# A change to a kernel

A Trainium2 kernel in raw Bass. Each change is traced through the code before it is run; then its result is given, and at the end why.

## The inputs

From the reference program:

~~~python
D_MODEL = 2048
BATCH = 1
SEQ = 256
DEPTH = 1
GRID_W = 64
CTX_LEN = 256
N_MOD = 6
RMS_EPS = 1e-6
RWKV_HEAD = 64
RWKV_DIM = D_MODEL
RWKV_HEADS = RWKV_DIM // RWKV_HEAD
N_DIR = 2
DECAY_LORA = 96
ICLR_LORA = 96
GATE_LORA = 256
LNX_EPS = 64e-5
GMLP_DIM = D_MODEL // 2
CHUNK = 128
GMLP_GROUPS = 8
GMLP_GROUP_CH = GMLP_DIM // GMLP_GROUPS
LN_EPS = 1e-5
D_FF = 5632
OFF_K = RWKV_DIM
OFF_V = 2 * RWKV_DIM
OFF_DEC = 3 * RWKV_DIM
OFF_ICLR = OFF_DEC + N_DIR * DECAY_LORA
OFF_GATE = OFF_ICLR + N_DIR * ICLR_LORA
RWKV_COLS = OFF_GATE + GATE_LORA
OFF_GATES = RWKV_COLS + 2 * GMLP_DIM
IN_COLS = OFF_GATES + 2 * D_MODEL
kernel_name = "hybrid_rwkv7_chunkmlp_convffn_dit_layer"
~~~

The reference program's inputs, by name, type and shape:

~~~text
x: float32 [1, 256, 2048]
c: float32 [1, 2048]
ctx: float32 [1, 256, 2048]
c_ctx: float32 [2048]
w_mod: float32 [1, 2048, 12288]
b_mod: float32 [1, 12288]
g_pre1: float32 [1, 2048]
g_post1: float32 [1, 2048]
g_pre2: float32 [1, 2048]
g_post2: float32 [1, 2048]
w_in: float32 [1, 2048, 12928]
conv_rwkv: float32 [1, 3, 6784]
w0: float32 [1, 2, 2048]
w_decay_up: float32 [1, 2, 96, 2048]
a0: float32 [1, 2, 2048]
w_iclr_up: float32 [1, 2, 96, 2048]
w_gate_up: float32 [1, 256, 2048]
k_k: float32 [1, 2048]
k_a: float32 [1, 2048]
r_k: float32 [1, 32, 64]
lnx_g: float32 [1, 2048]
lnx_b: float32 [1, 2048]
ln_v_g: float32 [1, 1024]
ln_v_b: float32 [1, 1024]
w_spatial: float32 [1, 8, 128, 128]
b_spatial: float32 [1, 8, 128]
w_proj_a: float32 [1, 2048, 2048]
w_proj_b: float32 [1, 1024, 2048]
w_out: float32 [1, 2048, 2048]
w_up: float32 [1, 2048, 11264]
conv_ffn: float32 [1, 3, 3, 11264]
w_down: float32 [1, 5632, 2048]
~~~

## The kernel

This version passes the check below. Parts that the changes do not touch are left out, as marked.

~~~python
from contextlib import ExitStack
import numpy as np
import concourse.bass as bass
from concourse import mybir
F32 = mybir.dt.float32
F32R = mybir.dt.float32r
ALU = mybir.AluOpType
ACT = mybir.ActivationFunctionType
P = 128
D = 2048
KT = D // P
T = 256
TT = 512
HEAD = 64
C = 64
NCH = TT // C
# ... lines 17 to 21 left out
FF = 5632
FT = FF // P
GRID = 64
ROWS = T // GRID
NMOD = 6 * KT
REG = KT * P
LEVELS = 6
DECAY_C = float(np.exp(-0.5))
# ... lines 30 to 36 stand in the diff
KK_MIN = 1e-24
LN_SHIFT = 20
PK, PR, PV, PW0, PA0, PKK, PKA, PRK, PLG, PLB, PHW0, PHA0, PHKA, POKA = 0, 3, 6, 9, 11, 13, 14, 15, 16, 17, 18, 20, 22, 23
NPAR = 18
NPARX = 24
PHASES = [("mod", (8, 8, 8, 8)), ("lora", (2, 2, 1, 1)), ("pair", (PAIRS, PAIRS, PAIRS, 4 * PAIRS)),
          ("gv", (2, 2, 2, 2)), ("gu", (2, 2, 2, 2)), ("merge", (KT,) * 4), ("out", (4,) * 4),
          ("up", (FT // 2,) * 4), ("down", (KT,) * 4)]
SPLIT = {"gu": 0, "merge": GG, "out": GG + 4 * KT, "up": GG + 5 * KT, "down": GG + 5 * KT + 2 * FT}
POOL_COLS = 4 * P
def width(phase, r):
    if phase == "down":
        return FT // 4 * P
# ... lines 50 to 57 left out
def layer_kernel(nc, io):
    ctx = ExitStack()
    with ctx:
        def sb(name, *shape):
            return ctx.enter_context(nc.sbuf_tensor(name, list(shape), F32))
        def bank(name):
            return ctx.enter_context(nc.psum_tensor(name, [P, 512], F32))
        def sem(name):
            return ctx.enter_context(nc.semaphore(name))
        at_ring = (nc.sbuf_base + 31) // 32 * 32
        ring = sb("ring", P, 4, REG)
        at_hT = nc.sbuf_base
        hT = sb("hT", P, KT, TT)
        at_arena = nc.sbuf_base
        arena = sb("arena", P, ARENA)
        def rounded(name, base, offset, *shape):
            return nc.alloc_sbuf_tensor_at(name, [P, *shape], F32R, offset=base + 4 * offset)
        ident = sb("ident", P, P)
        ones = sb("ones", P, P)
        blk = sb("blk", P, P)
        score_mask = sb("score_mask", P, 2, P)
        off_mask = sb("off_mask", P, 2, LEVELS, C)
        eye2 = sb("eye2", P, C)
        scan_mask = sb("scan_mask", P, TT)
        modT = sb("modT", P, NMOD, 2)
        bmod = sb("bmod", P, NMOD)
        gains = sb("gains", P, 4, KT)
        scal = sb("scal", P, 8)
        cvec = sb("cvec", P, KT, 2)
        csil = sb("csil", P, KT, 2)
        csilp = sb("csilp", P, KT, QUAD)
        part_sum = sb("part_sum", P, 2)
        params = sb("params", P, PAIRS, NPAR)
        paramx = sb("paramx", P, PAIRS, NPARX)
        par_a = sb("par_a", P, NPARX)
        par_ak = sb("par_ak", P, NPARX)
        par_v = sb("par_v", P, NPARX)
        par_vk = sb("par_vk", P, NPARX)
        par_vo = sb("par_vo", P, NPARX)
# ... lines 97 to 102 stand in the diff
            v = arena[:, top[0]:top[0] + n]
            top[0] += n
            assert top[0] <= ARENA, top
            if len(shape) == 1:
                return v
            names = "abcd"[:len(shape)]
            return v.rearrange("p (" + " ".join(names) + ") -> p " + " ".join(names),
                               **{k: s for k, s in zip(names, shape)})
        lora_act = view(4, TT)
        gate_act = view(2, T)
        lora_w = view(6, P)
        kx, rx, vx, kkx = view(TT), view(T), view(TT), view(TT)
        eN = [view(TT) for _ in range(2)]
        kk2, kkn = eN[0], eN[1]
        ew = [view(TT) for _ in range(2)]
        ea = [view(TT) for _ in range(2)]
        cumP = [view(TT) for _ in range(2)]
# ... lines 120 to 123 left out
        kdir = [view(TT) for _ in range(2)]
        X = [view(NCH, 2, C) for _ in range(2)]
        KRn = [view(NCH, 2, C) for _ in range(2)]
        KR = [view(NCH, 2, C) for _ in range(2)]
        SC = [[view(NCH, 2, C) for _ in range(2)] for _ in range(2)]
# ... lines 129 to 135 stand in the diff
        bon = view(T)
        yd = [view(T) for _ in range(2)]
        mod_sb = arena[:, top[0] - 2 * T:top[0]].rearrange("p (a b) -> p a b", b=P)
        rhs_sb = [view(C) for _ in range(2)]
        ST = [[view(HEAD) for _ in range(2)] for _ in range(2)]
        STw = [view(HEAD) for _ in range(2)]
        ra, rb, rc, yr_out = view(T), view(T), view(T), view(T)
        x_sq = arena[:, 8192:8192 + KT * TT].rearrange("p (a b) -> p a b", a=KT)
        def at(offset, *shape):
            top[0] = offset
            return view(*shape)
        xT = at(0, KT, T)
        yg_lo = at(GG * T, GG, T)
        w_hi = at(KT * T, 2, REG)
        FFA = KT * T + 2 * REG
        vg = at(FFA, 2, G)
# ... lines 152 to 157 left out
        ug = [view(T) for _ in range(2)]
        vcur = [view(2, P) for _ in range(2)]
        ssp = [view(T) for _ in range(2)]
        assert top[0] <= FFA + 2 * KT * T
        m_lo = at(FFA + KT * T, KT, T)
        sq = view(KT, T)
        yr = at(FFA + 3 * KT * T, KT, T)
        top[0] += KT * T
        sga, sgb = view(T), view(T)
# ... lines 167 to 175 stand in the diff
        mixT = hT[:, :, 0:T]
        x_out = w_hi.rearrange("p a b -> p (a b)").rearrange("p (a b) -> p a b", a=KT)
        h2_lo = hT[:, :, 0:T]
        w_hi_r = rounded("w_hi_r", at_arena, KT * T, 2, REG)
# ... lines 180 to 187 left out
        ff_hi_r = rounded("ff_hi_r", at_arena, FFA, FT, T)
        ff_lo_r = rounded("ff_lo_r", at_arena, FFA + FT * T, FT, T)
        hT_r = rounded("hT_r", at_hT, 0, KT, TT)
        h_lo_r = hT_r[:, :, T:TT]
        h2_lo_r, h2_hi_r = hT_r[:, :, 0:T], hT_r[:, :, T:TT]
# ... lines 193 to 196 left out
        Q = [bank(f"Q{n}") for n in range(4)]
        loaded = [sem(f"region{r}_loaded") for r in range(4)]
        used = [sem(f"region{r}_used") for r in range(4)]
        consts_ld = sem("consts_loaded")
        x_ld = sem("x_loaded")
        seen = sem("waits_seen")
# ... lines 203 to 241 left out
        yr_stored = sem("rwkv_out_stored")
        yr_free = sem("rwkv_out_buffer_free")
        yr_ld = sem("rwkv_out_reloaded")
        xt_sb = sem("token_major_copied")
# ... lines 246 to 251 stand in the diff
        zz_ps = [sem(f"inverse_z_done{d}") for d in range(2)]
        rhs_ps = [sem(f"rhs_done{d}") for d in range(2)]
        rhs_cp = [sem(f"rhs_copied{d}") for d in range(2)]
        u_ps = [sem(f"u_done{d}") for d in range(2)]
# ... lines 256 to 311 left out
        def chunks(v):
            return v.rearrange("p (c t) -> p c t", t=C)
        class Steps:
            def __init__(self, eng, s):
                self.eng, self.sem, self.base, self.n, self.seen = eng, s, 0, 0, 0
                self.fixed = 0
            def tick(self, ins):
                ins.then_inc(self.sem, 1)
                self.n += 1
                return self.n
            def need(self, n):
                if n > self.seen:
                    self.eng.wait_ge(self.sem, self.base + n)
                    self.seen = n
            def enter(self, i, per):
                self.fixed += self.n
                self.base = i * per + self.fixed
                self.n = self.seen = 0
                self.per = per
            def straight(self):
                self.fixed += self.n
                self.base = self.fixed
                self.n = self.seen = 0
            def leave(self, passes):
# ... lines 336 to 338 left out
                self.n = self.seen = 0
        def lora_cols(n):
            return TT if n < 4 else T
        def lora_tile(n):
            return lora_act[0:LORA, n] if n < 4 else gate_act[:, n - 4]
# ... lines 344 to 349 stand in the diff
            return v[:, :, None].to_broadcast([P, v.shape[-1], n])
        block = ctx.enter_context(nc.Block())
        @block.sync
        def _(sp):
            def load(r, phase, k, i, per, src):
                sp.wait_ge(used[r], i * per + (loads_before(phase)[r] + k + 1))
                n = src.shape[-1] if len(src.shape) == 2 else None
                p = src.shape[0]
                sp.dma_start(ring[0:p, r, 0:n], src).then_inc(loaded[r], 16)
            sp.dma_start(cvec[:], io["cvec"]).then_inc(consts_ld, 16)
            for t, name in ((ident, "ident"), (ones, "ones"), (blk, "blk"), (score_mask, "score_mask"),
                            (off_mask, "off_mask"), (eye2, "eye2"), (scan_mask, "scan_mask"), (bmod, "bmod"),
                            (gains, "gains"), (params, "params"), (conv_lora, "conv_lora"), (scal, "scal"),
                            (part_sum, "part_sum")):
                sp.dma_start(t[:], io[name]).then_inc(consts_ld, 16)
# ... lines 365 to 409 left out
            sp.dma_start(conv_all, io["conv_ffn"]).then_inc(cw_ld, 16)
# ... lines 411 to 434 left out
        def _(pe):
            mm = nc.tensor.matmul
# ... lines 437 to 440 left out
            def small():
                pe.sem_inc(seen, 1)
            for r in range(4):
                pe.sem_inc(used[r], 1)
            pe.sem_inc(proj_ps, 1)
            pe.sem_inc(pair_done, 1)
            pe.sem_inc(rs_rdy, 1)
            pe.sem_inc(kr_cp, 4)
            pe.sem_inc(yr_free, 1)
# ... lines 450 to 464 left out
            pe.wait_ge(consts_ld, 16 * NCONST)
            pe.wait_ge(csil_rdy, 1)
            pe.sem_inc(mod_cp, 1)
            pe.sem_inc(mod_rdy, 1)
            pe.sem_inc(mod_sum, 1)
            def mod_four(i):
# ... lines 471 to 474 left out
                pe.sem_inc(seen, 1)
# ... lines 476 to 498 left out
            pe.sem_inc(pb_free[0], 1)
            pe.sem_inc(pb_free[1], 1)
# ... lines 501 to 510 left out
            def item(p, n):
# ... lines 512 to 514 left out
                if n == SSQ:
                    pe.wait_ge(kksq_rdy, p + 1)
                    mm(PB[SSQ % 2][:, :], blk[:, :], kk2, start=True, stop=True).then_inc(proj_ps, 1)
# ... lines 518 to 521 left out
            def gv_part(h, bank, lo, hi):
                for x in range(lo, hi):
# ... lines 524 to 527 left out
                    last = mm(bank[n][:, :], hT[:, kt, n * P:(n + 1) * P], ring[:, r, (kt % 4) * 512:(kt % 4 + 1) * 512],
# ... lines 529 to 538 left out
            def body(i, more):
# ... lines 540 to 542 left out
                for ch in range(NCH):
                    for h in range(2):
                        hr = slice(64 * h, 64 * h + 64)
                        last = mm(CH[0][hr, ch * C:(ch + 1) * C], vx[:, ch * C:(ch + 1) * C], ident[:, hr],
# ... lines 547 to 549 left out
                mm(CH[1][:, 0:T], blk[:, :], rc, start=True, stop=True)
                for k in range(2):
                    last = mm(CH[1][:, T:2 * T], lora_w[:, 4 + k, :], gate_act[:, k], start=(k == 0), stop=(k == 1))
                last.then_inc(gb_ps, 1)
                pe.wait_ge(rs_rdy, i + 1)
                for d in range(2):
# ... lines 556 to 559 left out
                    for s in range(2):
                        for c in range(4):
                            for h in range(2):
                                rows = slice(64 * h, 64 * h + 64)
                                ch = 4 * s + c
                                if s == 0:
                                    last = mm(Q[h][:, c * P:(c + 1) * P], X[d][rows, ch], KRn[d][rows, ch],
                                              start=True, stop=True)
                                else:
                                    last = mm(Q[2 + h][:, c * C:(c + 1) * C], X[d][rows, ch], KRn[d][rows, ch, 0],
# ... lines 570 to 575 left out
                    for s in range(2):
                        pe.wait_ge(sc_sb, i * 4 + 2 * d + s + 1)
                        for c in range(4):
                            ch = 4 * s + c
                            last = nc.tensor.transpose(Q[2 * s + 1][:, c * P:(c + 1) * P], X[d][:, ch], ident[:, :])
                        last.then_inc(xt_ps, 1)
                    for ch in range(NCH):
                        for h in range(2):
                            rows, orow = slice(64 * h, 64 * h + 64), slice(64 - 64 * h, 128 - 64 * h)
                            last = mm(Q[0][orow, ch * C:(ch + 1) * C], KRn[d][rows, ch, 0], X[d][rows, ch, 1 - h],
# ... lines 586 to 588 left out
                        project(i + 1, 1, *((10, 12), (14, KT))[d])
                    else:
                        gv_part(0, PB, *((4, 6), (8, 10))[d])
                pe.wait_ge(xt_sb, i * 4 + 4)
# ... lines 593 to 606 stand in the diff
                        between(i + 1, 3 * lv)
                    else:
                        behind_last(3 * lv)
                    for d in range(2):
# ... lines 611 to 625 stand in the diff
                            region(3, "pair", lv - 1, i, 4)
                            mod_tile(3, CH[1], lv - 1)
                        if more >= 1:
                            between(i + 1, 3 * lv + 1 + d)
                        else:
                            behind_last(3 * lv + 1 + d)
# ... lines 632 to 634 left out
                for s in range(NCH):
                    if more >= 1 and 1 <= s <= 6:
                        project(i + 1, 2, s + 9, s + 10)
                    for d in range(2):
                        ch = chunk_at(d, s)
                        if s:
                            pe.wait_ge(st_sb[d], i * 7 + s)
                        else:
                            pe.wait_ge(z_rdy[d], i * LEVELS + LEVELS)
                        small()
                        for h in range(2):
                            rows, orow = slice(64 * h, 64 * h + 64), slice(64 - 64 * h, 128 - 64 * h)
                            last = mm(CH[d][orow, 0:C], SC[d][h][rows, ch, 0], VU[d][rows, ch, h],
                                      start=True, stop=(s == 0))
                            if s:
                                last = mm(CH[d][orow, 0:C], KR[d][rows, ch, 0], ST[d][s % 2][rows, :],
# ... lines 651 to 658 left out
                    for d in range(2):
                        ch = chunk_at(d, s)
                        pe.wait_ge(rhs_cp[d], i * NCH + s + 1)
                        small()
                        for h in range(2):
                            hr = slice(64 - 64 * h, 128 - 64 * h)
                            last = mm(CH[d][hr, C:2 * C], ZU[d][hr, ch], rhs_sb[d][hr, :], start=True, stop=True)
# ... lines 666 to 668 left out
                    for d in range(2):
                        ch = chunk_at(d, s)
                        for h in range(2):
                            pe.wait_ge(u_sb[d][h], i * NCH + s + 1)
                        if s < NCH - 1:
                            for h in range(2):
                                last = mm(CH[d][64 * h:64 * h + 64, 2 * C:3 * C], XT[d][:, ch, 64 * h:64 * h + 64],
                                          VU[d][:, ch, h], start=True, stop=True)
                            last.then_inc(st_ps[d], 1)
                    for d in range(2):
                        ch = chunk_at(d, s)
                        if s >= 4:
                            if s > 4:
                                pe.wait_ge(y_sb[d], i * 4 + s - 4)
                            for h in range(2):
                                rows = slice(64 * h, 64 * h + 64)
                                mm(Q[2 * d][rows, 0:C], VU[d][:, ch, h], SC[d][h][:, ch, 1], start=True, stop=False)
                            for h in range(2):
                                rows = slice(64 * h, 64 * h + 64)
                                last = mm(Q[2 * d][rows, 0:C], ST[d][s % 2][rows, :], KR[d][rows, ch, 1],
# ... lines 689 to 693 left out
                mm(Q[0][:, 0:T], blk[:, :], ra, start=True, stop=True).then_inc(mean_ps, 1)
# ... lines 695 to 697 left out
                mm(Q[1][:, 0:T], blk[:, :], rb, start=True, stop=True).then_inc(var_ps, 1)
# ... lines 699 to 721 left out
            pe.sem_inc(yg_rdy, 2)
            pe.sem_inc(gs_ps, 2)
# ... lines 724 to 740 left out
            pe.sem_inc(me_act, 2)
            pe.sem_inc(m_rdy, 1)
# ... lines 743 to 758 left out
            pe.sem_inc(o_sb, 4)
# ... lines 760 to 763 left out
            def out_four(i, first):
                for r in range(4):
# ... lines 766 to 772 left out
                    if r or not first:
                        pe.wait_ge(o_sb, i * 4 + r + 4)
                        add_square(sq[:, bass.ds(i * 4 + r - 1, 1), :].rearrange("p a b -> p (a b)"),
                                   first=first and r == 1)
# ... lines 777 to 784 left out
            pe.sem_inc(up_cv, 2)
            pe.sem_inc(ff_rdy, 2)
# ... lines 787 to 799 left out
            pe.sem_inc(dn_sb, 2)
            def down_two(i, first):
                for q in range(2):
                    pe.wait_ge(dn_sb, i * 2 + q + 1)
                    for r in range(4):
                        split_tile("down", i * 2 + q, r)
                        if first and q == 0:
                            pe.wait_ge(pool_lo, GG + KT + (r + 1) * (FT // 4))
# ... lines 808 to 820 left out
        def _(act):
# ... lines 822 to 830 left out
            act.wait_ge(consts_ld, 16 * NCONST)
# ... lines 832 to 857 left out
            def centre(p, n, par):
                product(n, "pair", 0, p, 1)
                c = (PK, PR, PV)[n]
                f((kx, rx, vx)[n], PB[SLOT[n] % 2][:, 0:T if n == 1 else TT], ACT.Identity, scale=par[:, c + 1:c + 2]).then_inc(cv_mid, 1)
# ... lines 862 to 890 left out
            def body(i, more):
# ... lines 892 to 895 left out
                for h in range(2):
                    hr = slice(64 * h, 64 * h + 64)
# ... lines 898 to 913 left out
                for s in range(NCH):
# ... lines 915 to 919 left out
                    if s >= 4:
                        for d in range(2):
                            ch = chunk_at(d, s)
                            act.wait_ge(y_ps[d], i * 4 + s - 3)
                            f(yd[d][:, ch * C:(ch + 1) * C], Q[2 * d][:, 0:C], ACT.Copy).then_inc(y_sb[d], 1)
# ... lines 925 to 995 left out
            def out_four(i):
                for r in range(4):
                    highs("out", i, r, 4, "up")
                    product(r, "out", 0, i, 1)
                    to = bass.ds(i * 4 + r, 1)
                    f(mixT[:, to, :].rearrange("p a b -> p (a b)"), four[r][:, 0:T], ACT.Copy)
                    f(sq[:, to, :].rearrange("p a b -> p (a b)"), four[r][:, 0:T], ACT.Square).then_inc(o_sb, 1)
# ... lines 1003 to 1017 left out
            def up_four(i, first=False):
# ... lines 1019 to 1021 left out
                for r in range(4):
# ... lines 1023 to 1027 left out
                    f(cv[r], four[r][:, 0:T], ACT.Identity, scale=convw_a[:, r, 4:5]).then_inc(up_mid, 1)
# ... lines 1029 to 1042 left out
            def down_one(i, q, last=False):
                for r in range(4):
                    if r < 2 or not last:
                        k, to = (q, r + 2) if r < 2 else (q + 1, r - 2)
                        act.wait_ge(loaded[to], i * 32 + 16 * (loads_before("down")[to] + k + 1))
                        act.wait_ge(used[r], i * 2 + (loads_before("down")[r] + q + 2))
                        f(w_hi_r[:, r % 2, 0:FT // 4 * P], ring[:, to, 0:FT // 4 * P], ACT.Copy).then_inc(hi_rdy, 1)
                product(3, "down", q, i, 2)
                f(mixT[:, bass.ds(i * 2 + q, 1), :].rearrange("p a b -> p (a b)"), Q[2 + q][:, 0:T], ACT.Copy)
                f(sqd[q], Q[2 + q][:, 0:T], ACT.Square).then_inc(dn_sb, 1)
# ... lines 1053 to 1059 left out
        def _(dve):
            V = Steps(dve, dve_step)
            tt, ts, stt = nc.vector.tensor_tensor, nc.vector.tensor_scalar, nc.vector.scalar_tensor_tensor
            def product(r, phase, k, i, per):
                dve.wait_ge(used[r], product_count(r, phase, k, i, per))
            def flow(*ins):
                for x in ins:
                    V.need(V.tick(x))
            dve.wait_ge(consts_ld, 16 * NCONST)
# ... lines 1069 to 1077 left out
            tt(csilp[:, :, 0:2], csil[:], cvec[:], ALU.mult).then_inc(csil_rdy, 1)
# ... lines 1079 to 1118 left out
            def times(out, x, y):
                return tt(out, chunks(x), chunks(y), ALU.mult)
            def inputs(p, n):
                if n == 0:
                    ts(kkx, kx, par(PKK), None, ALU.mult).then_inc(kk0_rdy, 1)
                if n in (1, 3):
                    d = n // 2
                    dve.wait_ge(pb_free[d], item_count(p, (W0, W1)[d]))
                    flow(ts(ew[d], ew[d], 0.5, 0.5, ALU.mult, ALU.add))
                    flow(nc.vector.tensor_tensor_scan(cumP[d], scan_mask[:, :], ew[d], 0.0, ALU.mult, ALU.add))
# ... lines 1129 to 1131 left out
                if n in (2, 4):
                    d = n // 2 - 1
                    tt(ew[d], cumP[d], ew[d], ALU.subtract).then_inc(cum_rdy, 1)
                    dve.wait_ge(pb_free[1 - d], item_count(p, (A0, A1)[d]))
                    m = V.tick(ts(kdir[d], ea[d], par(PHKA), par(POKA), ALU.mult, ALU.add))
                    V.tick(ts(ea[d], ea[d], 0.5, 0.5, ALU.mult, ALU.add))
                    V.need(m)
                    V.tick(tt(kdir[d], kdir[d], kx, ALU.mult))
                if n == 5:
                    V.need(V.n)
                    flow(tt(rc, kdir[0][:, 0:T], kdir[1][:, 0:T], ALU.add))
                    stt(rc, rc, par(PRK), rx, ALU.mult, ALU.mult).then_inc(rc_rdy, 1)
                    dve.wait_ge(kkr_rdy, p + 1)
                    tt(kkx, kkx, kkn, ALU.mult).then_inc(kk_rdy, 1)
                if n == 6:
                    dve.wait_ge(kk_rdy, p + 1)
                    V.tick(tt(ea[0], ea[0], kkx, ALU.mult))
                    V.tick(tt(ea[1], ea[1], kkx, ALU.mult))
                    dve.wait_ge(kr_cp, p * 4 + 4)
                if n in (7, 9):
                    d = n // 2 - 3
                    dve.wait_ge(exp_rdy, p * 2 + d + 1)
                    V.tick(times(KRn[d][:, :, 0], kkx, eEx[d]))
                    V.tick(times(KRn[d][:, 0:LCH, 1], rx, eIn[d][:, 0:T]))
                if n in (8, 9):
                    d = n - 8
                    V.need(V.n)
                    for h in range(2):
                        rows = slice(64 * h, 64 * h + 64)
                        V.tick(times(X[d][rows, :, h], kdir[d][rows, :], eN[d][rows, :]))
                        last = times(X[d][rows, :, 1 - h], ea[d][rows, :], eN[d][rows, :])
                        if h == 0:
                            V.tick(last)
                    last.then_inc(x_rdy, 1)
            def body(i, more):
# ... lines 1167 to 1170 left out
                V.tick(nc.vector.tensor_copy(wc[:], wcn[:]))
                dve.wait_ge(gb_ps, i + 1)
                tt(bon, CH[1][:, 0:T], vx[:, 0:T], ALU.mult).then_inc(bonv_rdy, 1)
                for d in range(2):
                    for s in range(2):
                        dve.wait_ge(sc_ps, i * 4 + 2 * d + s + 1)
                        for h in range(2):
                            if s == 0:
                                last = tt(SC[d][h][:, 0:LCH].rearrange("p c a t -> p c (a t)"),
                                          Q[h][:, :].rearrange("p (c n) -> p c n", c=LCH),
                                          wide(score_mask[:, d, :], LCH), ALU.mult)
                            else:
                                last = tt(SC[d][h][:, LCH:NCH, 0], chunks(Q[2 + h][:, 0:T]),
                                          wide(score_mask[:, d, 0:C], LCH), ALU.mult)
                            if h == 0:
# ... lines 1186 to 1216 stand in the diff
                for s in range(NCH):
                    dve.wait_ge(rhs_ps[0], i * NCH + s + 1)
                    nc.vector.tensor_copy(rhs_sb[0], CH[0][:, 0:C]).then_inc(rhs_cp[0], 1)
                    if s == 1:
# ... lines 1221 to 1224 left out
                    if 0 < s < NCH - 1:
                        for d in range(2):
                            dve.wait_ge(st_sb[d], i * 7 + s)
                            w = V.tick(ts(STw[d], ST[d][s % 2], decay[d], None, ALU.mult))
# ... lines 1229 to 1245 left out
                tt(ra, yd[0], yd[1], ALU.add).then_inc(ysum_rdy, 1)
# ... lines 1247 to 1252 left out
                flow(tt(ra, ra, rb, ALU.mult))
                flow(ts(ra, ra, par_vo[:, PLG:PLG + 1], par_vo[:, PLB:PLB + 1], ALU.mult, ALU.add))
                dve.wait_ge(bonv_rdy, i + 1)
                flow(tt(ra, ra, bon, ALU.add))
# ... lines 1257 to 1262 stand in the diff
            dve.wait_ge(pb_free[0], item_count(0, K_))
            dve.wait_ge(pb_free[1], item_count(0, R_))
            for n in range(10):
                inputs(0, n)
# ... lines 1267 to 1278 left out
            tt(h_lo_r, hT[:, :, 0:T], as_f32(h_hi_r[:, :, :]), ALU.subtract).then_inc(hl_rdy, 1)
            def low(phase, i, r):
                if phase == "merge" and r % 4 == 0:
# ... lines 1282 to 1284 left out
                    flow(nc.vector.tensor_copy(w_hi_r[:, 0, REG // 2:], ring[:, 0, REG // 2:]))
                dve.wait_ge(hi_rdy, split_count(phase, i, r))
                r, n = r % 4, width(phase, r % 4) - (POOL_COLS if phase == "up" else 0)
                tt(w_lo_r[:, r, 0:n], ring[:, r, 0:n], as_f32(w_hi_r[:, r % 2, 0:n]), ALU.subtract).then_inc(lo_rdy, 1)
# ... lines 1289 to 1297 left out
            for n in range(2):
                for h in range(2):
                    m = V.tick(nc.vector.bn_stats(bn[:, n, h, :], vg[:, n, h * 512:(h + 1) * 512]))
# ... lines 1301 to 1304 left out
            for n in range(2):
                flow(ts(vg[:, n], vg[:, n], mv[:, n, 0:1], vrs[:, n:n + 1], ALU.subtract, ALU.mult))
            dve.wait_ge(late_ld, 48)
            for i in range(2):
                for r in range(4):
                    to = slice((i * 4 + r) * P, (i * 4 + r + 1) * P)
                    dve.wait_ge(gs_ps, i * 4 + r + 1)
                    flow(tt(vcur[r % 2], vg[:, :, to], vrow[:, 0, to][:, None, :].to_broadcast([P, 2, P]), ALU.mult))
                    tt(vcur[r % 2], vcur[r % 2], vrow[:, 1, to][:, None, :].to_broadcast([P, 2, P]),
# ... lines 1314 to 1316 left out
                    flow(tt(ssp[r % 2].rearrange("p (a b) -> p a b", a=2),
                            CH[r % 2][:, 0:T].rearrange("p (a b) -> p a b", a=2),
                            bsp[:, i * 4 + r:i * 4 + r + 1, :].to_broadcast([P, 2, P]), ALU.add))
                    dve.wait_ge(gu_act, i * 4 + r + 1)
                    tt(yg_lo[:, i * 4 + r, :], ssp[r % 2], ug[r % 2], ALU.mult).then_inc(yg_rdy, 1)
                    if (i, r) == (0, 1):
                        dve.wait_ge(yrh_rdy, 1)
                        tt(yr_lo_r[:, :, :], yr, as_f32(yr_hi_r[:, :, :]), ALU.subtract).then_inc(yrl_rdy, 1)
            def merge_four(i):
                for r in range(4):
                    lows("merge", i, r, KT, "out")
                    if r >= 2:
# ... lines 1329 to 1331 left out
                        m = V.tick(tt(o, g, Q[r][:, 0:T], ALU.mult))
                V.need(m)
                tt(m_lo[:, bass.ds(i, 1), :].rearrange("p a b -> p (a b)"), mta, mtb, ALU.add).then_inc(m_rdy, 1)
# ... lines 1335 to 1345 left out
            def normed_residual(n, gain, at, out, done):
# ... lines 1347 to 1349 left out
                for kt in range(KT + 1):
                    if kt < KT:
                        m[kt] = V.tick(stt(mixT[:, kt, :], mixT[:, kt, :], gcol[:, kt, 0:1], rstd[:, 0:T], ALU.mult, ALU.mult))
                    if kt:
                        V.need(m[kt - 1])
                        tt(out[:, kt - 1, :], xT[:, kt - 1, :], mixT[:, kt - 1, :], ALU.add).then_inc(done, 1)
# ... lines 1356 to 1359 left out
            for kt in range(KT + 2):
                if kt < KT:
                    stt(h2_lo[:, kt, :], xT[:, kt, :], gcol[:, kt, 1:2], rstd[:, 0:T], ALU.mult, ALU.mult).then_inc(h2_raw, 1)
                if kt >= 2:
                    dve.wait_ge(h2h_rdy, kt - 1)
                    stt(h2_lo_r[:, kt - 2], h2_lo[:, kt - 2], modT[:, 3 * KT + kt - 2, 0:1], as_f32(h2_hi_r[:, kt - 2]),
                        ALU.add, ALU.subtract).then_inc(h_rdy, 1)
# ... lines 1367 to 1369 left out
            def taps(i, j, half, prev):
                if half == 0:
                    dve.wait_ge(up_mid, i * 4 + 2 * j + 2)
                for n in range(4 * half, 4 * half + 4):
                    a, b = side[n]
                    for q in range(2):
                        r = 2 * j + q
                        orow, irow = slice(max(0, -a), ROWS - max(0, a)), slice(max(0, a), ROWS - max(0, -a))
                        ocol, icol = slice(max(0, -b), GRID - max(0, b)), slice(max(0, b), GRID - max(0, -b))
# ... lines 1379 to 1381 left out
                        last = stt(grid(cv[r])[:, orow, ocol], grid(four[r][:, 0:T])[:, irow, icol],
                                   convw_v[:, r, w:w + 1], grid(cv[r])[:, orow, ocol], ALU.mult, ALU.add)
                        if (n, q) != (7, 1):
                            prev[q] = V.tick(last)
# ... lines 1386 to 1388 left out
            def gated(i, j):
                dve.wait_ge(up_act, i * 2 + j + 1)
                tt(ff_lo[:, bass.ds(i * 2 + j, 1), :].rearrange("p a b -> p (a b)"), sil[j], cv[2 * j + 1],
                   ALU.mult).then_inc(ff_rdy, 1)
            def up_four(i, carry):
# ... lines 1394 to 1396 left out
                lows("up", i, 0, FT // 2, "down")
                if carry is not None:
                    dve.wait_ge(up_cv, i * 2 + 2)
                V.need(V.tick(nc.vector.tensor_copy(convw_v, conv_all[:, bass.ds(i, 1)].rearrange("p a m n -> p (a m) n"))))
                prev = taps(i, 0, 0, [0, 0])
                lows("up", i, 1, FT // 2, "down")
# ... lines 1403 to 1405 left out
                lows("up", i, 2, FT // 2, "down")
                prev = taps(i, 1, 0, [0, 0])
                lows("up", i, 3, FT // 2, "down")
# ... lines 1409 to 1414 left out
            with dve.Fori(1, FT // 2 - 1) as i:
                V.enter(i - 1, 31)
                up_four(i, [0, 0])
            V.leave(FT // 2 - 2)
            prev = up_four(FT // 2 - 1, [0, 0])
            taps(FT // 2 - 1, 1, 1, prev)
            gated(FT // 2 - 1, 1)
            def low_down(i, k):
                dve.wait_ge(hi_rdy, i * 8 + (SPLIT["down"] + k + 3))
                r, n = (k + 2) % 4, FT // 4 * P
                tt(w_lo_r[:, r, 0:n], ring[:, r, 0:n], as_f32(w_hi_r[:, r % 2, 0:n]), ALU.subtract).then_inc(lo_rdy, 1)
            with dve.Fori(0, KT // 2 - 1) as i:
                for k in range(8):
                    low_down(i, k)
            for k in range(6):
                low_down(KT // 2 - 1, k)
# ... lines 1431 to 1438 stand in the diff
                    nc.gpsimd.tensor_copy(KR[d][:, 0:LCH], KRn[d][:, 0:LCH]).then_inc(kr_cp, 1)
                    nc.gpsimd.tensor_copy(KR[d][:, LCH:NCH, 0], KRn[d][:, LCH:NCH, 0]).then_inc(kr_cp, 1)
                pool.wait_ge(vt_sb, i + 1)
                pool.wait_ge(kr_cp, i * 4 + 8)
                pool.sem_inc(seen, 1)
# ... lines 1444 to 1446 left out
                pool.sem_inc(seen, 1)
                pool.dma_start(io["yr"][:, bass.ds(i, 1), :].rearrange("p a b -> p (a b)"), yr_out).then_inc(yr_stored, 16)
                pool.wait_ge(yr_stored, i * 16 + 16)
                pool.sem_inc(yr_free, 1)
            def split(ready, count, lo, hi_r, lo_r, i, n):
                lo, hi_r, lo_r = (one(v, i) for v in (lo, hi_r, lo_r))
                pool.wait_ge(ready, count)
                pool.sem_inc(seen, 1)
                nc.gpsimd.tensor_copy(hi_r, lo).then_inc(pool_hi, 1)
                pool.wait_ge(pool_hi, n)
                pool.sem_inc(seen, 1)
                nc.gpsimd.tensor_tensor(lo_r, lo, as_f32(hi_r), ALU.subtract).then_inc(pool_lo, 1)
# ... lines 1459 to 1464 left out
            def up_four(i, first):
                for r in range(4):
                    pool.wait_ge(hi_rdy, split_count("up", i, r))
                    pool.sem_inc(seen, 1)
                    nc.gpsimd.tensor_tensor(w_lo_r[:, r, REG - POOL_COLS:], ring[:, r, REG - POOL_COLS:],
                                            as_f32(w_hi_r[:, r % 2, REG - POOL_COLS:]), ALU.subtract).then_inc(up_lo, 1)
                    if r % 2 and not first:
# ... lines 1472 to 1475 left out
            with pool.Fori(1, FT // 2) as i:
                up_four(i, False)
            ff_split(FT - 2)
            ff_split(FT - 1)
def tiles(w):
    k, n = w.shape
    return w.reshape(k // P, P, n // P, P).transpose(2, 1, 0, 3).reshape(n // P, P, -1)
def columns(v):
    v = v.reshape(v.shape[:-1] + (-1, P))
    return np.moveaxis(v, -1, 0)
def masks():
    s, t = np.arange(C)[:, None], np.arange(C)[None, :]
    two = lambda m: np.concatenate([m, m], axis=0)
    score = np.stack([np.concatenate([two(s < t), two(s <= t)], 1), np.concatenate([two(s > t), two(s >= t)], 1)], 1)
    off = np.zeros((P, 2, LEVELS, C), bool)
    for lv in range(LEVELS):
        b = 1 << lv
        near = (s // (2 * b) == t // (2 * b)) & (s // b != t // b)
        off[:, 0, lv] = two(near & (s < t))
        off[:, 1, lv] = two(near & (s > t))
    scan = np.ones((P, TT), bool)
    scan[:, ::C] = False
    return {"score_mask": score, "off_mask": off, "eye2": two(s == t), "scan_mask": scan,
            "part_sum": np.eye(QUAD)[np.arange(P) % QUAD][:, :2], "ident": np.eye(P), "ones": np.ones((P, P)),
            "blk": np.kron(np.eye(2), np.ones((HEAD, HEAD)))}
def host_layout(a):
# ... lines 1502 to 1509 left out
    t["xT_all"] = x.T.reshape(KT, P, TT).transpose(1, 0, 2)
# ... lines 1511 to 1541 left out
    u = tiles(a["w_up"][0]).reshape(2, FT, P, REG)
    t["w_up"] = u.transpose(1, 0, 2, 3).reshape(2 * FT, P, REG)
    cf = a["conv_ffn"][0].reshape(9, 2, FT // 2, 2, P)
    t["conv_ffn"] = cf.transpose(4, 2, 3, 1, 0).reshape(P, FT // 2, 4, 9)
    dn = a["w_down"][0].reshape(4, FT // 4, P, KT, P)
    t["w_down"] = dn.transpose(3, 0, 2, 1, 4).reshape(4 * KT, P, -1)
    scal = np.zeros((P, 8))
    scal[:, :4] = [RMS_EPS, LN_EPS, LNX_EPS, 0.5 * LN_SHIFT * np.log(2.0)]
    t["scal"] = scal
    t.update(masks())
    return {k: np.ascontiguousarray(v, dtype=np.float32) for k, v in t.items()}
# ... lines 1553 to 1559 stand in the diff
    io["yr"] = nc.dram_tensor("yr_scratch", (P, KT, T), F32).ap()
    layer_kernel(nc, io)
    r = run_bass_kernel_spmd(nc, [{k + "_dram": v for k, v in arrays.items()}], core_ids=[0])
    out = r.results[0]["out_dram"]
    return out.transpose(1, 0, 2).reshape(D, T).T.reshape(1, T, D)
~~~

## The check

Each version is built for the chip and then run in the instruction-level simulator with its race detector on. The run must end, and the outputs must be finite and agree with the reference within bounds. A version can fail by a data race, a semaphore race, a deadlock, NaN or inf, wrong values, a read of memory that it has not written, or a refusal by the build. The simulator fills memory that was never written with NaN and refuses most reads of bytes that still belong to an earlier tile.

## Change 1, to the kernel above

~~~diff
--- before.py
+++ after.py
@@ -30,7 +30,7 @@
 NCONST = 14
 QUAD = P // 4
 BODY_STEPS = 65
-ARENA = 32100
+ARENA = 30720
 RMS_EPS = 1e-6
 LNX_EPS = 64e-5
 LN_EPS = 1e-5
@@ -97,6 +97,11 @@
         conv_lora = sb("conv_lora", P, 6, 3)
         rstd = sb("rstd", P, TT)
         gcol = sb("gcol", P, KT, 2)
+        tuz = sb("tuz", P, 2 * (LEVELS - 2) * TT + 2 * T)
+        def tuz_view(n, *shape):
+            d, lv = n // LEVELS, n % LEVELS
+            at = d * (LEVELS - 2) * TT + lv * TT if lv < LEVELS - 2 else 2 * (LEVELS - 2) * TT + d * T
+            return tuz[:, at:at + shape[0] * shape[1]].rearrange("p (a b) -> p a b", a=shape[0])
         top = [0]
         def view(*shape):
             n = int(np.prod(shape))
@@ -129,7 +134,9 @@
         NL = [view(NCH, C) for _ in range(2)]
         ZU = [view(NCH, C) for _ in range(2)]
         ZL = [view(NCH, C) for _ in range(2)]
-        TU = [view(NCH, C) for _ in range(2)]
+        TU = [[tuz_view(d * LEVELS + lv, NCH, C) for lv in range(LEVELS - 2)] + [tuz_view(d * LEVELS + LEVELS - 2, NCH, C // 2)]
+              for d in range(2)]
+        tu_last = [TU[d][LEVELS - 2] for d in range(2)]
         XT = [view(NCH, P) for _ in range(2)]
         VU = [view(NCH, 2, C) for _ in range(2)]
         gT = view(T)
@@ -167,9 +174,9 @@
         mta, mtb = view(T), view(T)
         assert top[0] <= FFA + 2 * FT * T
         ff_lo = at(FFA + FT * T, FT, T)
-        conv_all = view(FT // 2, 4, 9)
-        convw_a, convw_v = view(4, 9), view(4, 9)
-        sqd = [view(T) for _ in range(2)]
+        conv_all = tuz[:, 0:36 * FT // 2].rearrange("p (a b c) -> p a b c", b=4, c=9)
+        convw_a, convw_v = (tuz[:, 1024 + 36 * n:1060 + 36 * n].rearrange("p (a b) -> p a b", a=4) for n in range(2))
+        sqd = [tuz[:, 1100 + n * T:1100 + (n + 1) * T] for n in range(2)]
         off_flat = off_mask[:].rearrange("p a b c -> p (a b c)")
         cv = [off_flat[:, n * T:(n + 1) * T] for n in range(3)] + [scan_mask[:, 0:T]]
         sil = [scan_mask[:, T:2 * T], score_mask[:].rearrange("p a b -> p (a b)")]
@@ -246,6 +253,7 @@
         vt_ps = sem("v_token_major_done")
         vt_sb = sem("v_token_major_copied")
         vt_all = sem("v_token_major_both")
+        eye_rdy = sem("inverse_unit_columns_ready")
         z_rdy = [sem(f"inverse_ready{d}") for d in range(2)]
         tu_ps = [sem(f"inverse_t_done{d}") for d in range(2)]
         tu_sb = [sem(f"inverse_t_masked{d}") for d in range(2)]
@@ -344,6 +352,15 @@
         four = [PB[0], PB[1], CH[0], CH[1]]
         def chunk_at(d, s):
             return (s + 4) % NCH if d == 0 else NCH - 1 - s
+        def part(v, b, odd):
+            names = "p n two b" if len(v.shape) == 2 else "p c n two b"
+            w = v.rearrange(("p " if len(v.shape) == 2 else "p c ") + "(n two b) -> " + names, two=2, b=b)
+            return w[:, :, odd, :] if len(v.shape) == 2 else w[:, :, :, odd, :]
+        def packed(v, b):
+            return v[:, 0:T].rearrange("p (c n b) -> p c n b", c=NCH, b=b)
+        def spread(v, b):
+            return v[:, None, :, :].to_broadcast([v.shape[0], NCH, C // 2 // b, b])
+        U_ODD, L_ODD = (1, 0), (0, 1)
         def wide(v, n):
             return v[:, None, :].to_broadcast([P, n, v.shape[-1]])
         def deep(v, n):
@@ -593,14 +610,17 @@
                 pe.wait_ge(nl_sb, i * 2 + 2)
                 pe.wait_ge(bonv_rdy, i + 1)
                 pe.wait_ge(g_rdy, i + 1)
+                pe.wait_ge(eye_rdy, i * 4 + 4)
                 for lv in range(LEVELS - 1):
+                    b = 2 << lv
                     for d in range(2):
                         pe.wait_ge(z_rdy[d], i * LEVELS + lv + 1)
                         small()
                         for ch in range(NCH):
+                            to = slice(ch * C // 2, (ch + 1) * C // 2)
                             for h in range(2):
                                 hr = slice(64 - 64 * h, 128 - 64 * h)
-                                last = mm(Q[2 * d][hr, ch * C:(ch + 1) * C], NL[d][hr, ch], ZU[d][hr, ch],
+                                last = mm(Q[2 * d][hr, to], NL[d][hr, ch], part(ZU[d][hr, ch], b, U_ODD[d]),
                                           start=True, stop=True)
                         last.then_inc(tu_ps[d], 1)
                     if more >= 1:
@@ -611,15 +631,18 @@
                         pe.wait_ge(tu_sb[d], i * (LEVELS - 1) + lv + 1)
                         small()
                         for ch in range(NCH):
+                            to = slice(ch * C // 2, (ch + 1) * C // 2)
                             for h in range(2):
                                 hr = slice(64 - 64 * h, 128 - 64 * h)
-                                last = mm(Q[2 * d + 1][hr, ch * C:(ch + 1) * C], ZL[d][hr, ch], TU[d][hr, ch],
-                                          start=True, stop=True)
+                                t = TU[d][lv][hr, ch]
+                                last = mm(Q[2 * d + 1][hr, to], ZL[d][hr, ch],
+                                          part(t, b, U_ODD[d]) if lv < LEVELS - 2 else t, start=True, stop=True)
                         if lv < LEVELS - 2:
                             for ch in range(NCH):
+                                to = slice(ch * C // 2, (ch + 1) * C // 2)
                                 for h in range(2):
                                     hr = slice(64 - 64 * h, 128 - 64 * h)
-                                    last = mm(Q[2 * d][hr, ch * C:(ch + 1) * C], TU[d][hr, ch], ZL[d][hr, ch],
+                                    last = mm(Q[2 * d][hr, to], TU[d][lv][hr, ch], part(ZL[d][hr, ch], b, L_ODD[d]),
                                               start=True, stop=True)
                         last.then_inc(zz_ps[d], 1)
                         if lv and d == 1:
@@ -1186,31 +1209,39 @@
                                 V.tick(last)
                         last.then_inc(sc_sb, 1)
                     dve.wait_ge(sc_sb, i * 4 + 2 * d + 2)
+                    first = tu_last[d].rearrange("p c (n b) -> p c n b", b=1)
                     for h in range(2):
                         hr = slice(64 - 64 * h, 128 - 64 * h)
-                        m = V.tick(tt(TU[d][hr], SC[d][h][hr, :, 0],
-                                      off_mask[hr, d, 0, :][:, None, :].to_broadcast([64, NCH, C]), ALU.mult))
+                        m = V.tick(tt(first[hr], part(SC[d][h][hr, :, 0], 1, U_ODD[d]),
+                                      spread(part(off_mask[hr, d, 0, :], 1, U_ODD[d]), 1), ALU.mult))
                     V.need(m)
-                    flow(tt(ZU[d], wide(eye2[:, :], NCH), TU[d], ALU.subtract))
+                    flow(tt(part(ZU[d], 1, U_ODD[d]), spread(part(eye2[:, :], 1, U_ODD[d]), 1), first, ALU.subtract))
                     dve.wait_ge(nl_ps, i * 2 + d + 1)
                     tt(NL[d], chunks(Q[0][:, :]), wide(score_mask[:, 1 - d, 0:C], NCH), ALU.mult).then_inc(nl_sb, 1)
                     dve.wait_ge(nl_sb, i * 2 + d + 1)
-                    flow(tt(TU[d], NL[d], wide(off_mask[:, 1 - d, 0, :], NCH), ALU.mult))
-                    tt(ZL[d], wide(eye2[:, :], NCH), TU[d], ALU.subtract).then_inc(z_rdy[d], 1)
+                    flow(tt(first, part(NL[d], 1, L_ODD[d]), spread(part(off_mask[:, 1 - d, 0, :], 1, L_ODD[d]), 1), ALU.mult))
+                    tt(part(ZL[d], 1, L_ODD[d]), spread(part(eye2[:, :], 1, L_ODD[d]), 1), first,
+                       ALU.subtract).then_inc(z_rdy[d], 1)
                 if more >= 1:
                     outer(i + 1, 1, par_v)
+                dve.wait_ge(eye_rdy, i * 4 + 4)
                 for lv in range(LEVELS - 1):
+                    b = 2 << lv
                     for d in range(2):
                         dve.wait_ge(tu_ps[d], i * (LEVELS - 1) + lv + 1)
-                        tt(TU[d], chunks(Q[2 * d][:, :]), wide(off_mask[:, d, lv + 1, :], NCH), ALU.mult).then_inc(tu_sb[d], 1)
+                        to = part(TU[d][lv], b, U_ODD[d]) if lv < LEVELS - 2 else packed(tu_last[d].rearrange("p c t -> p (c t)"), b)
+                        tt(to, packed(Q[2 * d], b), spread(part(off_mask[:, d, lv + 1, :], b, U_ODD[d]), b),
+                           ALU.mult).then_inc(tu_sb[d], 1)
                     if more >= 1:
                         inputs(i + 1, 2 * lv)
                     for d in range(2):
                         dve.wait_ge(zz_ps[d], i * (LEVELS - 1) + lv + 1)
-                        last = tt(ZU[d], ZU[d], chunks(Q[2 * d + 1][:, :]), ALU.subtract)
+                        z = part(ZU[d], b, U_ODD[d])
+                        last = tt(z, z, packed(Q[2 * d + 1], b), ALU.subtract)
                         if lv < LEVELS - 2:
                             V.tick(last)
-                            last = tt(ZL[d], ZL[d], chunks(Q[2 * d][:, :]), ALU.subtract)
+                            z = part(ZL[d], b, L_ODD[d])
+                            last = tt(z, z, packed(Q[2 * d], b), ALU.subtract)
                         last.then_inc(z_rdy[d], 1)
                     if more >= 1:
                         inputs(i + 1, 2 * lv + 1)
@@ -1257,6 +1288,7 @@
                 dve.wait_ge(g_rdy, i + 1)
                 dve.wait_ge(yr_free, i + 1)
                 tt(yr_out, ra, gT, ALU.mult).then_inc(pair_done, 1)
+            flow(nc.vector.memset(tuz[:], 0.0))
             fetch(par_v, 0)
             outer(0, 0, par_v)
             outer(0, 1, par_v)
@@ -1431,8 +1463,14 @@
             normed_residual(4, 3, 5 * KT, x_out, out_rdy)
         @block.gpsimd
         def _(pool):
+            pool.wait_ge(consts_ld, 16 * NCONST)
+            pool.sem_inc(seen, 1)
             with pool.Fori(0, PAIRS) as i:
                 pool.wait_ge(pair_done, i + 1)
+                pool.sem_inc(seen, 1)
+                for d in range(2):
+                    for z, odd in ((ZU[d], L_ODD[d]), (ZL[d], U_ODD[d])):
+                        nc.gpsimd.tensor_copy(part(z, 1, odd), spread(part(eye2[:, :], 1, odd), 1)).then_inc(eye_rdy, 1)
                 pool.wait_ge(x_rdy, i * 2 + 2)
                 pool.sem_inc(seen, 1)
                 for d in range(2):
@@ -1553,7 +1591,7 @@
 def kernel(**inputs):
     import concourse.bacc as bacc
     from concourse.bass_utils import run_bass_kernel_spmd
-    nc = bacc.Bacc("TRN2", target_bir_lowering=False, num_devices=1)
+    nc = bacc.Bacc("TRN2", target_bir_lowering=False, num_devices=1, dynamic_dma_scratch_size=2048)
     arrays = host_layout({k: np.asarray(v) for k, v in inputs.items()})
     io = {k: nc.dram_tensor(k + "_dram", v.shape, F32, kind="ExternalInput").ap() for k, v in arrays.items()}
     io["outT"] = nc.dram_tensor("out_dram", (P, KT, T), F32, kind="ExternalOutput").ap()
~~~

### Trace

1. Hunks in order.
 - ARENA falls from 32100 to 30720 floats.
 - New tensor `tuz`, 2·4·512 + 512 = 4608 floats, with `tuz_view`.
 - TU becomes, per direction, four [8,64] buffers and one [8,32] buffer (`tu_last`), outside the arena.
 - `conv_all`, `convw_a`, `convw_v` and `sqd` move into tuz.
 - New semaphore `eye_rdy`; helpers `part`, `packed`, `spread`, `U_ODD`, `L_ODD`.
 - PE: waits for eye_rdy, and the level matmuls write 32 columns per chunk into Q[2d] and Q[2d+1].
 - DVE: level 0 writes half of the columns of ZU and ZL; later levels update half-columns.
 - DVE: `memset(tuz)` before the pairs.
 - Pool: waits for the constants, then writes the other ZU/ZL columns per pair.
 - The DMA scratch is set to 2048.

2. Space. tuz adds 18432 bytes per partition and the arena gives back 1380·4 = 5520, so growth is 12912. The scratch drops from 16384 to 2048, freeing 14336. Net: 1424 bytes fewer, so the total does not grow.
 Does a 2048-byte scratch hold the Pool DMA? The printed one stores [128, 256] fp32, one 1 KiB run per partition. The Trainium skill gives 9 read and 9 write descriptors of 16 bytes per engine for such a shape, 144 per ring in all. Sixteen partitions of 2048 bytes give 2048 descriptors, which is ample.

3. Does the arena still fit? The up phase ends at FFA + 2·FT·T = 8192 + 22528 = 30720, exactly ARENA.
 Pair phase, printed views: up to cumP 9216; kdir, X, KRn, KR, SC bring 20480; NL, ZU, ZL 23552; XT and VU 27648; gT, bon, yd 28672; rhs_sb, ST, STw 29184; ra to yr_out 30208. Lines 120–123 are left out, so up to 512 floats of hidden views fit. ew is overwritten with the exclusive sum and cumP is kept, which suits eEx and eIn being aliases, but that is not printed.

4. tuz layout. d=0, lv 0..3 at 0..2048; d=1 at 2048..4096; last buffers at 4096 and 4352, ending at 4608. conv_all takes 0..792, convw 1024..1096, sqd 1100..1612: disjoint among themselves.
 Could the conv_ffn DMA land while TU lives? Its wait is left out. In the old layout conv_all lay at 30720..31512, and at least rc and yr_out lay there or above, so the passing code already had to order that load after the last yr_out use. TU's last use (zz_ps for level 4) precedes that on the DVE, through to `pair_done`. The chain covers it.

5. Shapes. `part(ZU,1,odd)` is [P,8,32,1]; eye2 part [P,32,1] is broadcast to [P,8,32,1]. At lv=0, b=2: part [P,8,16,2], packed Q [P,8,16,2], mask spread [P,8,16,2]. At lv=2, b=8: [P,8,4,8]. At lv=4, b=32: [P,8,1,32], and tu_last flattens to 256 then packs to the same.
 Is tensor_tensor within its pattern limit? The skill gives it three 3-D patterns, with partitions carried separately; c, n, b are three free dims. One PSUM input and one SBUF input: legal. For `first[hr]`, SC and off_mask both start at the same partition.
 The matmul moving operand is [64,n,b] against 32 output columns. Multi-dim moving operands against a flat output already occur with `KRn[d][rows, ch]`, and 32 elements match on each side.

6. Algebra. For d=0 off_mask keeps s<t with s//b ≠ t//b inside one 2b block, so column t has odd t//b: U_ODD[0]=1. For d=1, s>t gives the even block: 0. ZL is the transpose, so its columns are the opposite: L_ODD=(0,1).
 Pool fills ZU with L_ODD and ZL with U_ODD, exactly the columns DVE skips, with identity values. Since ZU is block-diagonal at size b, the correction Z·N·Z lies only in U_ODD columns. In TUᵀ·ZL the rows of TU are in the opposite half, so only L_ODD columns of ZL change. Half-updates are exact.

7. Is the unwritten half of TU read? `mm(Q[2 * d][hr, to], TU[d][lv][hr, ch], ...)` takes all 64 columns as weights. The complement must be zero, and `flow(nc.vector.memset(tuz[:], 0.0))` writes it and waits. Each level has its own buffer with a fixed b, so zeros persist over the pairs. Level 4 uses only the packed buffer as moving operand. Closed by the memset; PE reaches TU only after tu_sb, which follows it.

8. tu_last doubles as `first`. U product, ZU subtraction under `flow`, then the NL product overwrites `first` under `flow`, then ZL reads it. At lv=4 it is rewritten after tu_ps, which follows z_rdy. In the next pair the PE's reading of it is behind zz_ps. Ordered.
 Ticks per direction remain 2+1+1 in the set-up, and one per direction and level below 4, so BODY_STEPS = 65 still matches. The memset's tick lies outside the body, in a straight stretch.

9. eye_rdy. Pool adds 4 per pair. PE and DVE wait for i·4+4: 4 for pair 0, 40 for pair 9, 4·PAIRS for the last. The next four increments need pair_done of pair i, which the DVE gives after both its own wait and the PE's (through tu_ps). No early meeting and no cycle: pool's copies for pair i need only body i−1.

10. Pool writes against readers. For i ≥ 1, pair_done follows the final yd sums, which depend on every ZU matmul of pair i−1. For i=0, PE increments pair_done at the start, so pool writes ZU and ZL as soon as `consts_ld` is 224 (14 loads).
 Could that strike an early arena alias? x_sq ends at 16384; ZU starts at 21504 plus any hidden floats, and mod_sb sits on yd, above VU. No printed overlap; left-out early views are not known.
 Pool and DVE may write ZU at once, but in interleaved distinct fp32 columns. No byte is shared, and both later consumers wait for eye_rdy. DVE's own later updates follow its eye_rdy wait.

11. Arena buffers after TU shift down 1024 floats. Could an overlapped phase now meet them? XT goes to about 22528 and VU to about 24576. Aliases there include yr (20480..24576) and sga to mtb (24576..25600), used after all pairs' stores. In the last pair the printed overlapped work is `gv_part` into PSUM; vg starts at 8192, where nothing moved.

12. PSUM. Level matmuls use columns 0..255 of the same Q banks, behind the same tu_ps, tu_sb, zz_ps and z_rdy handshakes; PE overwrites Q[2d] only after tu_sb says DVE has read it. No new bank pairing.

13. Weighing. No printed fault was found. The riskiest new access is the PE's full read of TU, closed by the memset; next is the pool's concurrent interleaved write to ZU/ZL, closed by `pe.wait_ge(eye_rdy, i * 4 + 4)` and its DVE twin. What remains is the left-out arena lines and the reduced scratch. The forecast is a pass.

Verdict before the run: it passes the check (chance of passing: 79 in 100).

### Result

The version passed the check. It also gave the right result on a Trainium2 chip.

## Why change 1 passed

A near version read memory that it had not written, or went out of bounds:

~~~text
RuntimeError: Attempt to read data for sbuf tensor eye2 (id: 14) accessed memory that's uninitialized
~~~

From that version to this one:

~~~diff
--- before.py
+++ after.py
@@ -1464,4 +1464,6 @@
         @block.gpsimd
         def _(pool):
+            pool.wait_ge(consts_ld, 16 * NCONST)
+            pool.sem_inc(seen, 1)
             with pool.Fori(0, PAIRS) as i:
                 pool.wait_ge(pair_done, i + 1)
~~~

The new Pool copies read `eye2` ahead of `pool.wait_ge(x_rdy, i * 2 + 2)`. The only wait before them inside the loop is `pool.wait_ge(pair_done, i + 1)`. For pair 0 that needs 1, and PE supplies it with `pe.sem_inc(pair_done, 1)`, which stands above PE's own wait for the constants. So `pair_done` says nothing about the load of `eye2`.

The line that closes this is `pool.wait_ge(consts_ld, 16 * NCONST)`: 16 · 14 = 224. The sync engine issues `cvec` and 13 further loads, `eye2` among them, each adding 16, so 224 is reached only when all 14 have landed. That full count is the rule; the Trainium skill's DMA page says an intermediate value does not tell which bytes have landed.

The near version differs only by this wait and its `seen` increment, and its message names uninitialized `eye2`. The message does not name the instruction; the Pool copy of pair 0 is likely, since DVE waits for the same 224 before its reads. In the kernel before the change, Pool's printed compute came after `x_rdy`, which DVE raises only behind its own wait on the constants.

The trace in hindsight. The forecast was right. Step 10 came nearest: it saw that PE raises `pair_done` at the start and that Pool then goes on `consts_ld` 224. It asked only about what Pool writes, never about its read of `eye2`, and step 13 ranked other accesses as riskiest.

Step 11 is false twice. "XT goes to about 22528 and VU to about 24576": by step 3's own sum they start at 23552 and 25600, plus any hidden floats. "sga to mtb (24576..25600)": after `yr` ends at 24576, `top[0] += KT * T` adds 4096, so they span 28672..29696. The conclusion does not depend on either.

Steps 3, 4 and 10 leaned on left-out lines; the pass settles those for the checked run.

To carry over. When a change gives an engine its first read of a loaded constant ahead of its old waits, check that this engine waits for the full load count, or that the semaphore it waits on earlier is raised only behind such a wait, not pre-incremented ahead of it.
